# A change to a kernel

A Trainium2 kernel in Tile. Each change is traced through the code before it is run; then its result is given, and at the end why.

## The inputs

From the reference program:

~~~python
D_MODEL = 1024
BATCH = 1
SEQ = 256
DEPTH = 2
GRID_W = 64
CTX_LEN = 256
N_MIXERS = 2
CHUNK = 64
EPS = 1e-6
N_ADA = 6
M_HEADS = 4
M_DV = D_MODEL // M_HEADS
M_DK = M_DV // 2
M_CONV = 3
M_QK = M_HEADS * M_DK
M_V = M_HEADS * M_DV
M_PROJ = 2 * M_QK + 2 * M_V + 4 * M_HEADS
H_HEADS = 8
H_DK = 128
H_DV = D_MODEL // H_HEADS
H_K = H_HEADS * H_DK
H_V = H_HEADS * H_DV
H_PROJ = 3 * H_K + 2 * H_V
N_EXPERTS = 16
N_GROUPS = 4
E_PER_GROUP = N_EXPERTS // N_GROUPS
TOP_K = 2
D_EXPERT = 512
N_MLSTM = (DEPTH + 1) // 2
N_HGRN = DEPTH // 2
kernel_name = 'hybrid_mlstm_hgrn2_moe_dit'
_drawn_inputs = setup_inputs
def setup_inputs(seed: int = 0) -> dict:
    key = jax.random.key(seed)
    ks = iter(jax.random.split(key, 32))
    f32 = jnp.float32
    def w(shape, fan_in, scale=1.0):
        return (scale * fan_in ** -0.5) * jax.random.normal(next(ks), shape, f32)
    def gain(shape):
        return 1.0 + 0.05 * jax.random.normal(next(ks), shape, f32)
    def small(shape, s=0.02):
        return s * jax.random.normal(next(ks), shape, f32)
    forget_base = jnp.linspace(3.0, 6.0, M_HEADS, dtype=f32)
    zeros_h = jnp.zeros((M_HEADS,), f32)
    gate_base = jnp.concatenate([zeros_h, forget_base, zeros_h, forget_base])
    return {
        'x': jax.random.normal(next(ks), (BATCH, SEQ, D_MODEL), f32),
        'c': jax.random.normal(next(ks), (BATCH, D_MODEL), f32),
        'ctx': jax.random.normal(next(ks), (BATCH, CTX_LEN, D_MODEL), f32),
        'c_ctx': jax.random.normal(next(ks), (D_MODEL,), f32),
        'ada_w': w((DEPTH, D_MODEL, N_ADA * D_MODEL), D_MODEL, 0.5),
        'ada_b': small((DEPTH, N_ADA * D_MODEL)),
        'norm_mix_g': gain((DEPTH, D_MODEL)),
        'norm_ffn_g': gain((DEPTH, D_MODEL)),
        'final_g': gain((D_MODEL,)),
        'm_w_in': w((N_MLSTM, D_MODEL, M_PROJ), D_MODEL),
        'm_conv_w': w((N_MLSTM, M_CONV, 2 * M_QK), M_CONV),
        'm_conv_b': small((N_MLSTM, 2 * M_QK)),
        'm_gate_b': gate_base + small((N_MLSTM, 4 * M_HEADS), 0.1),
        'm_head_g': gain((N_MLSTM, M_V)),
        'm_w_out': w((N_MLSTM, M_V, D_MODEL), M_V),
        'h_w_in': w((N_HGRN, D_MODEL, H_PROJ), D_MODEL),
        'h_lower_bounds': small((DEPTH, 2 * H_K), 0.1),
        'h_head_g': gain((N_HGRN, H_V)),
        'h_w_out': w((N_HGRN, H_V, D_MODEL), H_V),
        'router_w': w((D_MODEL, N_EXPERTS), D_MODEL),
        'router_bias': small((N_EXPERTS,), 0.01),
        'e_w_gate': w((DEPTH, N_EXPERTS, D_MODEL, D_EXPERT), D_MODEL),
        'e_w_up': w((DEPTH, N_EXPERTS, D_MODEL, D_EXPERT), D_MODEL),
        'e_w_down': w((DEPTH, N_EXPERTS, D_EXPERT, D_MODEL), D_EXPERT),
    }
def setup_inputs(seed=0):
    import zlib
    import numpy as np
    out = dict(_drawn_inputs(seed))
    spreads = {}
    factors = {'m_conv_b': 8.0, 'm_head_g': 3.044, 'h_lower_bounds': 8.0, 'h_head_g': 2.81}
    for name, (base, spread) in spreads.items():
        noise = np.random.default_rng([zlib.crc32(name.encode()), seed]).standard_normal(out[name].shape)
        drawn = base * np.exp(spread * noise) if base else spread * noise
        out[name] = __import__('jax').numpy.asarray(drawn.astype(out[name].dtype))
    for name, factor in factors.items():
        out[name] = (out[name] * factor).astype(out[name].dtype)
    return out
~~~

## The kernel

This version passes the check below. Parts that the changes do not touch are left out, as marked.

~~~python
import math
from contextlib import ExitStack
import concourse.bass as bass
import concourse.tile as tile
from concourse import mybir
from concourse.masks import make_identity
import concourse._compat as _compat
def _warn_once_fixed(msg, *args, **kwargs):
    kwargs.pop("level", None)
_compat.warn_once_per_call_stack = _warn_once_fixed
_compat.log.warn_once_per_call_stack = _warn_once_fixed
FT = mybir.dt.float32
FR = mybir.dt.float32r
I32 = mybir.dt.int32
U32 = mybir.dt.uint32
AF = mybir.ActivationFunctionType
OP = mybir.AluOpType
# ... lines 18 to 23 left out
NE = 16
# ... lines 25 to 29 left out
class Net:
    def __init__(self, tc, st):
# ... lines 32 to 36 left out
        self.wk = st.enter_context(tc.tile_pool(name="wk", bufs=2))
        self.ps = st.enter_context(tc.tile_pool(name="ps", bufs=2, space=PSUM))
# ... lines 39 to 41 left out
        self.queue, self.limit, self.later = [], None, []
# ... lines 43 to 53 left out
        return self.ps.tile(list(shape), FT, name=tag, tag=tag, bufs={"mm": 4, "s": 2, "bc": 2}[tag])
# ... lines 55 to 79 left out
    def done(self, n=1):
        self.free += n
        self.pump()
# ... lines 83 to 94 left out
    def prep_unit(self, pool=False):
        key, fn, last = self.units.pop(0)
# ... lines 97 to 121 left out
        for _ in range(n):
# ... lines 123 to 168 left out
    def ada0_bias(self):
        nc = self.nc
        ab = self.ab0 = self.wk.tile([128, 512], FT, name="ab", tag="ab", bufs=2)
# ... lines 172 to 175 left out
    def ada0(self, norm):
        nc, ab = self.nc, self.ab0
# ... lines 178 to 198 left out
    def ada_bias(self, l, g):
        nc = self.nc
        ab = self.wk.tile([128, 512], FT, name="ab", tag="ab", bufs=2)
# ... lines 202 to 206 left out
    def ada(self, l, g, ahead=None):
        nc = self.nc
        ab = self.bias.pop(0)
# ... lines 210 to 257 left out
        return self.wk.tile([128, 256], mybir.dt.bfloat16, name="junk", tag="junk", bufs=1)[:, 0:n]
# ... lines 259 to 268 left out
    def normT(self, l, S, cols=False, dg=None):
# ... lines 270 to 286 left out
        def first(i, k2, f):
# ... lines 288 to 310 left out
        last = None
        for c, g in enumerate(todo):
# ... lines 313 to 316 left out
            last = new
            if early and g[0] == 1 or g is todo[-1]:
                second(*last)
                last = None
# ... lines 321 to 366 left out
    def gates(self, p):
# ... lines 368 to 371 left out
        F = F[0:36]
# ... lines 373 to 411 left out
    def m_proj(self, h, hT, out, ys=None):
        nc, mp = self.nc, self.mp
        if ys is None:
            ys = []
# ... lines 416 to 425 left out
        for _ in self.tok_proj(hT, range(4), ps):
# ... lines 427 to 429 left out
        for y in ys:
            nc.scalar.activation(y, y, AF.Silu)
        nc.vector.tensor_scalar(ys[0], ys[0], 128.0 ** -0.5, None, op0=OP.mult)
        out[:] = [ys[0], ys[1], V]
# ... lines 434 to 443 left out
    def m_core(self, h, q, k, V, H):
        nc, mp = self.nc, self.mp
        nm, Wt, pos = [], [], ({}, {})
        for d in range(2):
            b = self.psum("bc", [128, 512])
# ... lines 449 to 454 left out
            Wt.append(mp.tile([128, 10, 128], FT, name=f"W{d}", tag=f"W{d}"))
        for s in range(4):
            if s % 2 == 0:
                yield
            S = self.psum("s", [128, 512])
            nc.tensor.matmul(S, k[:, s * 128:(s + 1) * 128], q, start=True, stop=True)
            for d in range(2):
                W = Wt[d]
# ... lines 463 to 466 left out
                for r0, r1 in self.runs([t for t in ts if t != s]):
                    nc.scalar.activation(W[:, at[r0]:at[r0] + r1 - r0],
                                         nm[d][0][:, r0 * 128:r1 * 128].rearrange("p (a b) -> p a b", b=128),
                                         AF.Exp, bias=a)
                nc.scalar.activation(W[:, at[s]], nm[d][1][:, s], AF.Exp, bias=a)
                for r0, r1 in self.runs(ts):
                    x = W[:, at[r0]:at[r0] + r1 - r0]
                    nc.vector.tensor_tensor(x, x, S[:, r0 * 128:r1 * 128].rearrange("p (a b) -> p a b", b=128),
                                            op=OP.mult)
        for t in range(4):
            if t % 2 == 0:
                yield
# ... lines 479 to 493 left out
    def gate(self, H, hT, js, heads, u):
# ... lines 495 to 498 left out
        for _ in self.tok_proj(hT, js, ps):
            yield
        r = self.rstd([H[:, i, u * 256 + b * n:u * 256 + (b + 1) * n] for i in range(len(js)) for b in range(m)], n)
        gs = []
        for p in ps:
            gs.append(self.wk.tile([128, 512], FT, name="og", tag="t2"))
            nc.scalar.activation(gs[-1], p, AF.Sigmoid)
        yield
# ... lines 507 to 512 left out
    def gates_silu(self, H, hT):
# ... lines 514 to 517 left out
        for u in range(4):
            ps = []
            for _ in self.tok_proj(hT, (2, 3), ps):
                yield
            if u == 0:
                r = self.rsqrt(sums(0, 6), 1.0 / 128, 12)
            g = self.wk.tile([128, 2, 2, 128], FT, name="og", tag="t2")
# ... lines 525 to 527 left out
            if u == 3:
                r = self.rsqrt(sums(6, 8), 1.0 / 128, 4)
                yield
# ... lines 531 to 534 left out
    def readout(self, H, nj, gcol, out, cols=False):
# ... lines 536 to 539 left out
        for k in range(KT):
            if k == KT // 2:
                yield
            p = self.psum("bc", [128, 512])
# ... lines 544 to 552 left out
    def out_proj(self, ro, yT, S, g, l, side):
# ... lines 554 to 559 left out
        for u in range(4):
            x = slice(u * 256, (u + 1) * 256)
            ps = []
            for i, _ in enumerate(self.tok_proj(yT, range(nj), ps)):
                if u == 0:
                    next(ro, None)
# ... lines 566 to 569 left out
            for j in range(nj):
                t = self.wk.tile([128, 512], FT, name="upd", tag="t3")[:, 0:256]
# ... lines 572 to 578 left out
    def router_T(self, S, u):
# ... lines 580 to 582 left out
        for k in range(2):
            p = self.psum("bc")
# ... lines 585 to 594 left out
    def hgrn_consts(self):
# ... lines 596 to 616 left out
        sx, tx = [self.wk.tile([128, 512], I32, name=n, tag="t2")[:, 0:128] for n in ("sx", "tx")]
# ... lines 618 to 621 left out
        for a in range(7):
            v.tensor_scalar(tx, sx, a, None, op0=OP.arith_shift_right)
            for j in range(2):
                v.tensor_scalar(self.lm[:, a, j], tx, 1, None, op0=OP.is_equal)
        self.one255 = self.ones[:, 0:1].to_broadcast([128, 255])
    def h_chunk(self, w_in, h):
        src = w_in.rearrange("(k p) n -> p k n", p=128)
        self.add(("h", h), [(slice(a * 128, (a + 1) * 128), src[:, :, a * D + h * 128:a * D + (h + 1) * 128])
                            for a in range(3)], (KT, 384))
    def h_proj(self, h, hT, out):
        nc, hq = self.nc, self.hq
        v = nc.vector
        X = hq.tile([128, 2, 512], FT, name="X", tag="X", bufs=2)
        T = hq.tile([128, 3, 256], FT, name="T", bufs=2)
        Kc = hq.tile([128, 2, 256], FT, name="Kc", bufs=1)
        q = hq.tile([128, 256], FT, name="q", bufs=2)
        out[:] = [X, T, Kc, q]
        for a in range(3):
# ... lines 640 to 642 left out
            for k in range(KT):
                self.mm3(p[:, n0:], [x[:, k] for x in u], [x[:, k, n0:] for x in hT], k == 0, k == KT - 1)
                if a and k == 3:
                    yield
            if a == 0:
                nc.scalar.activation(q, p[:, 256:], AF.Sigmoid)
                v.tensor_tensor(q, p[:, 256:], q, op=OP.mult)
                yield
                continue
            d = a - 1
            om, l1 = self.oml[:, d, h:h + 1], self.lbm1[:, d, h:h + 1]
            s = self.wk.tile([128, 512], FT, name="sgm", tag="t2")
            nc.scalar.activation(s, p, AF.Sigmoid, scale=-1.0)
            f = self.wk.tile([128, 512], FT, name="fc", tag="t3")
            nc.scalar.activation(f[:, 0:256], s[:, 0:256], AF.Identity, scale=l1, bias=1.0)
            nc.scalar.activation(T[:, d], s[:, 256:], AF.Identity, scale=l1, bias=1.0)
            nc.scalar.activation(X[:, d, 0:256], s[:, 256:], AF.Copy, scale=om)
            if d == 0:
                nc.gpsimd.tensor_copy(T[:, 2], T[:, 0])
            P = f[:, 256:512]
            if d == 0:
                v.memset(P[:, 255:256], 1.0)
                v.tensor_tensor_scan(P[:, 254::-1], f[:, 255:0:-1], self.one255, 1.0, op0=OP.mult, op1=OP.mult)
            else:
                v.memset(P[:, 0:1], 1.0)
                v.tensor_tensor_scan(P[:, 1:256], f[:, 0:255], self.one255, 1.0, op0=OP.mult, op1=OP.mult)
            v.scalar_tensor_tensor(Kc[:, d], s[:, 0:256], om, P, op0=OP.mult, op1=OP.mult)
            v.tensor_tensor(X[:, 1 - d, 256:], q, T[:, d], op=OP.mult)
            yield
    def h_core(self, h, pr, I, O):
        nc, hq = self.nc, self.hq
        v = nc.vector
        X, T, Kc, q = pr
        hs = slice(h * 128, (h + 1) * 128)
        A = hq.tile([128, 2, 256], FT, name="A", bufs=2)
        Ad = view(A, 0, [[384, 2], [1, 128]])
        kqs, tl = {}, [T]
        def prep(a):
            hh = 1 << a
            nb = 256 // hh
            T = tl[-1]
# ... lines 684 to 686 left out
            v.tensor_tensor(view(X, 0, [[512 + hh, 2], [2 * hh, nb], [1, hh]]),
                            view(X, 0, [[512 + hh, 2], [2 * hh, nb], [1, hh]]),
                            view(T, 1, [[nb - 1, 2], [2, nb], [0, hh]]), op=OP.mult)
            T2 = hq.tile([128, 3 * 128], FT, name="T2", bufs=2)
            v.tensor_tensor(T2[:, 0:3 * nb // 2], view(T, 0, [[2, 3 * nb // 2]]), view(T, 1, [[2, 3 * nb // 2]]),
                            op=OP.mult)
            tl.append(T2)
        def score(k_, q_):
            p = self.psum("s", [128, 2, 128])
            for j in range(2):
                t = slice(j * 128, (j + 1) * 128)
# ... lines 698 to 705 left out
        p = self.psum("bc")
# ... lines 707 to 715 left out
        yield
        p = self.psum("bc")
# ... lines 718 to 728 left out
        yield
# ... lines 730 to 733 left out
        yield
# ... lines 735 to 738 left out
        T = tl[-1]
        qs = hq.tile([128, 2, 256], FT, name="qs", bufs=1)
        v.tensor_scalar(qs[:, 0, 128:], X[:, 1, 384:512], T[:, 0:1], None, op0=OP.mult)
        v.tensor_scalar(qs[:, 1, 0:128], X[:, 0, 256:384], T[:, 3:4], None, op0=OP.mult)
        nc.scalar.activation(qs[:, 0, 0:128], X[:, 1, 256:384], AF.Copy)
        nc.scalar.activation(qs[:, 1, 128:], X[:, 0, 384:512], AF.Copy)
        yield
        p5, p6 = level(5), level(6)
        p = self.psum("bc", [128, 2, 128])
# ... lines 748 to 752 left out
        yield
        for j in range(2):
            p = self.psum("bc", [128, 2, 128])[:, 0]
            t = slice(j * 128, (j + 1) * 128)
# ... lines 757 to 762 left out
    def moe_consts(self, router_w, router_bias):
# ... lines 764 to 769 left out
        it = self.wk.tile([128, 512], I32, name="it", tag="t2")
# ... lines 771 to 804 left out
    def route(self, l, S, side, rows):
        nc, wk, mo, v = self.nc, self.h2p, self.mo, self.nc.vector
        J = len(S)
        T = self.T = J * 128
        pi = wk.tile([128, 2, J], I32, name="pi", bufs=1)
        pb = wk.tile([128, 2, J], FT, name="pb", bufs=1)
        nc.gpsimd.iota(pi, pattern=[[T, 2], [128, J]], base=-4096, channel_multiplier=1)
# ... lines 812 to 825 left out
        if not self.chip:
            self.H2 = self.dr.tile([T, D], FT, name=f"H2_{l}")
        hs = self.hs
        def modulated(j):
# ... lines 830 to 834 left out
            if not self.chip:
# ... lines 836 to 839 left out
        bc = lambda a: a[:, None, :].to_broadcast([128, J, NE])
        sel = wk.tile([128, J, NE], FT, name="sel", bufs=1)
        v.tensor_tensor(sel, s, bc(self.rb), op=OP.add)
# ... lines 843 to 894 left out
        qi = wk.tile([128, 2, J], I32, name="qi", bufs=1)
        qs = wk.tile([128, 2, J], I32, name="qs", bufs=1)
        with nc.allow_low_precision(reason="whole numbers below 2^13"):
            v.tensor_reduce(qi, x, axis=AX.X, op=OP.add)
        self.pos = mo.tile([128, 2, J], FT, name="pos", bufs=1)
        v.tensor_copy(self.pos, qi)
        x0 = self.pickM(0, 0, self.pickP(0, 0))
# ... lines 902 to 907 left out
        self.x0 = self.xpose(x0, 0)
# ... lines 909 to 914 left out
        for k, j in kj:
            v.tensor_scalar(A[:, k, j], self.iotaS, sf[:, k, j:j + 1], None, op0=OP.is_equal)
            v.tensor_scalar(B[:, k, j], self.iotaC, cf[:, k, j:j + 1], pb[:, k, j:j + 1], op0=OP.is_equal, op1=OP.mult)
        yield
        for k, j in kj:
            nc.tensor.matmul(p2[:, 0], A[:, k, j], B[:, k, j], start=(k, j) == kj[0], stop=(k, j) == kj[-1])
        ix = mo.tile([128, 2, NE * 8], I32, name="slotix", bufs=1)
        f0 = hp.tile([128, 128], FT, name="f0")
        f1 = hp.tile([128, 128], FT, name="f1")
        v.tensor_scalar(f0, p2[:, 0], float(T - 4096), -2.0 * T, op0=OP.is_ge, op1=OP.mult)
# ... lines 925 to 928 left out
        NB = T // 64
        fl = wk.tile([1, NB, NE], FT, name="flf", bufs=1)
        self.fl = mo.tile([1, NB, NE], I32, name="fl", bufs=1)
        self.lv = mo.tile([1, NE], I32, name="lv", bufs=1)
        self.anym = mo.tile([1, 1], I32, name="anym", bufs=1)
        v.tensor_tensor(fl, p[0:1, None, 64:64 + NE].to_broadcast([1, NB, NE]), self.blk[:, :NB], op=OP.is_gt)
        v.tensor_tensor(self.lv, fl[:, 1], fl[:, 2], op=OP.add)
        with nc.allow_low_precision(reason="zero or one"):
            v.tensor_reduce(self.anym, fl[:, self.NP], axis=AX.X, op=OP.max)
        v.tensor_copy(self.fl, fl)
        fh = wk.tile([1, NB, NE], FT, name="fhf", bufs=1)
        self.fh = mo.tile([1, NB, NE], I32, name="fh", bufs=1)
        v.tensor_scalar(fh, self.blk[:, :NB], 32.0, None, op0=OP.add)
        v.tensor_tensor(self.fh, p[0:1, None, 64:64 + NE].to_broadcast([1, NB, NE]), fh, op=OP.is_gt)
        self.late = mo.tile([1, 1], I32, name="late", bufs=1)
# ... lines 944 to 949 stand in the diff
            self.moves(self.gather, 0)
            for e in range(1, self.AHEAD):
                self.gather(e, 0)
            for e in range(1, self.MORE):
                self.moves(self.gather, e)
        for i in sorted(set(side)):
            for k, j in kj:
                if side[j] == i:
                    v.tensor_scalar(B[:, k, j], self.iotaC, cf[:, k, j:j + 1], w[:, k, j:j + 1], op0=OP.is_equal,
                                    op1=OP.mult)
        yield
        for i in sorted(set(side)):
            sj = [(k, j) for k, j in kj if side[j] == i]
            for k, j in sj:
                nc.tensor.matmul(p2[:, 1 + i], A[:, k, j], B[:, k, j], start=(k, j) == sj[0], stop=(k, j) == sj[-1])
            nc.scalar.activation(self.sw[:, i], p2[:, 1 + i], AF.Copy)
    NP, AHEAD, MORE = 3, 3, 2
    def moe_tiles(self, late=False):
        nc = self.nc
# ... lines 969 to 979 stand in the diff
        if self.chip:
            self.xg = [tiles("xa", 2), *[tiles("xb", 1)] * 2]
            self.tokens(self.mo.tile([128, self.T], I32, name="it2", bufs=1))
            return
        self.xg = [tiles("xa", self.AHEAD + 1), tiles("xb", self.MORE + 1), tiles("xc", self.MORE + 1)]
        for x in sum(self.xg, []):
            nc.gpsimd.memset(x, 0.0)
    def tokens(self, t):
        self.it2 = t
        self.nc.gpsimd.iota(t, pattern=[[2, self.T]], base=0, channel_multiplier=0)
    def xtile(self, e, b):
        return self.xg[b][e % len(self.xg[b])]
    def ytile(self, e, b):
        return self.yt[b][e % len(self.yt[b])]
    def gather(self, e, b, x=None):
        nc = self.nc
        a = e * 8 + b
        nc.gpsimd.indirect_dma_start(
            out=self.xtile(e, b) if x is None else x, out_offset=None,
            in_=self.H2.rearrange("t (h c) -> (t h) c", h=2),
            in_offset=bass.IndirectOffsetOnAxis(ap=self.ix[:, 0, a:a + 1], axis=0),
            bounds_check=2 * self.T - 1, oob_is_err=False)
    def scatter(self, e, b):
        c = e * 8 + b
        self.nc.gpsimd.memset(self.spacer, 0.0)
        i = self.nc.gpsimd.indirect_dma_start(
            out=self.F[self.l].rearrange("t (h c) -> (t h) c", h=2),
            out_offset=bass.IndirectOffsetOnAxis(ap=self.ix[:, 1, c:c + 1], axis=0),
            in_=self.ytile(e, b), in_offset=None,
            bounds_check=4 * self.T - 1, oob_is_err=False)
        for x in self.scat:
            self.tc.declare_no_dep(i.ins, x.ins, reason="rows of other tokens or choices")
        self.scat.append(i)
    def pickP(self, e, b):
        v, J = self.nc.vector, self.T // 128
        t = self.pos
        if e or b:
            t = self.wk.tile([128, 2, J], FT, name="pt")
            v.tensor_scalar(t, self.pos, -512.0 * e - 64.0 * b, None, op0=OP.add)
        E = self.wk.tile([128, 512], FT, name="pe", tag="ab")[:, 0:J * 128].rearrange("p (k s) -> p k s", s=64)
        v.tensor_tensor(E, self.iotaS[:, None, 0:64].to_broadcast([128, 2 * J, 64]),
                        t.rearrange("p k j -> p (k j)")[:, :, None].to_broadcast([128, 2 * J, 64]), op=OP.is_equal)
        P = E[:, 0:J]
        v.tensor_tensor(P, P, E[:, J:], op=OP.add)
        return P
    def pickM(self, e, b, P):
        p = self.psum("s" if b else "bc")
        J = self.T // 128
        for j in range(J):
            for h in range(2):
                self.nc.tensor.matmul(p[64 * h:64 * h + 64], P[:, j], self.hs[j][:, h * 512:(h + 1) * 512], start=j == 0,
                                      stop=j == J - 1)
# ... lines 1032 to 1045 stand in the diff
        g = 32 if few else 64
        n = 8 * g
        for k in range(KT):
            if mid and k == KT // 2:
                next(mid)
            x = xT[:, k % 4, (k // 4) * 64:(k // 4) * 64 + g]
# ... lines 1052 to 1058 stand in the diff
    def downT(self, a, arm=0):
        nc = self.nc
        pt = self.psum("s" if arm else "bc")
# ... lines 1062 to 1098 stand in the diff
        return self.tc.Switch({eng[x][0]: eng[x][1].value_load(f, min_val=0, max_val=n - 1) for x in engines}, n)
    def moves(self, move, e, engines="g"):
        for arm in self.arms(self.lv[:, e:e + 1], 3, engines):
            for b in range(1, 1 + arm):
                move(e, b)
# ... lines 1104 to 1125 stand in the diff
                after(j)
    def more(self, W, e, b):
        if b >= self.T // 64:
            return
        for arm in self.arms(self.fl[:, b, e:e + 1], 2, "gpav"):
            if arm == 1:
                if W is None:
                    W = []
                    for i, w in enumerate(self.ew):
                        n = w.shape[2]
                        t = self.slot(("x", "x", "z" if self.chip else "y")[i]).rearrange("p (k n) -> p k n", n=n)
                        self.nc.gpsimd.dma_start(t, w[e].rearrange("(k p) f -> p k f", p=128))
                        W.append(t)
                x, y = self.xg[2][0], self.yt[2][0]
                if self.chip:
                    x = self.pickM(2, 2, self.pickP(e, b))
                else:
                    self.gather(e, b, x)
                a = self.gate_up(W, self.xpose(x, 1), 1)
                self.weigh(self.downM(W, self.downT(a, 1), True), e, b, y)
                self.combine(e, b, y)
                self.more(W, e, b + 1)
    def blocks(self, W, e, b, t):
        if b + 1 == self.NP:
            self.finish(W, e, b, t)
            return
        for arm in self.arms(self.fl[:, b + 1, e:e + 1], 2, "pav"):
            if arm == 0:
# ... lines 1154 to 1208 stand in the diff
        for i in range(3 * NE):
            e, m = divmod(i, 3)
            w = (wg, wu, wd)[m][l, e]
            n = w.shape[1]
            self.add(("e", l, e, m), [(slice(0, n), r(w))], (4096 // n, n), ("ppppxxy", "ppppxxzz")[l][i % (7 + l)])
        if l in self.F:
            T = self.F[l].shape[0] // 2
            for c in range(T // 256):
                self.add(("F", l, c), [(slice((2 * j + k) * D, (2 * j + k + 1) * D),
                                        self.F[l][k * T + (2 * c + j) * 128:k * T + (2 * c + j + 1) * 128][:, None, :])
                                       for j in range(2) for k in range(2)], (1, 4096))
    def zero_rows(self, l):
        z = self.wk.tile([128, 512], FT, name="z", tag="t3")
        self.nc.gpsimd.memset(z, 0.0)
        o = self.F[l].rearrange("(p r) (h c) -> p (r h) c", p=128, c=512)
        self.nc.scalar.dma_start(o, z[:, None, :].to_broadcast(list(o.shape)))
    def moe_layer(self, l, S, side, pools, ew):
        nc = self.nc
        J = len(S)
        chip = self.chip = l not in self.F
        self.T = J * 128
        self.ew = [w[l] for w in ew]
        with ExitStack() as ph:
            self.mo = ph.enter_context(self.pool(f"mo{l}", 2))
            self.wx["x"] = ph.enter_context(self.pool(f"wx{l}", SLOTS["x"]))
            if chip:
                self.wx["z"] = ph.enter_context(self.pool(f"wz{l}", SLOTS["z"]))
            self.l, self.S = l, S
            with self.pool(f"h2{l}", 1, "right") as self.h2p:
                rows, self.g2 = {}, {}
                for i in sorted(set(side)):
                    rows[3, i] = self.row(l, i, 3, self.h2p.tile([128, D], FT, name=f"r3{i}"), nc.sync)
                    t = self.g2[i] = self.mo.tile([128, 512], FT, name=f"g2{i}", bufs=1)
                    for h in range(2):
                        nc.sync.dma_start(t[64 * h:64 * h + 64], self.MD[l][i, 5 * D + h * 512:5 * D + (h + 1) * 512]
# ... lines 1244 to 1249 stand in the diff
                next(route)
                experts = self.experts(l, route)
                next(experts)
            if not chip:
                pools.close()
            self.ml = ph.enter_context(self.pool(f"ml{l}", 1))
            if not chip:
                self.wx["y"] = ph.enter_context(self.pool(f"wy{l}", SLOTS["y"], "right"))
            self.moe_tiles(late=True)
            for _ in experts:
                pass
            self.done(3)
            fs = None
# ... lines 1263 to 1269 stand in the diff
                        self.moves(self.combine, NE - 1, "pv")
                    for arm in self.arms(self.anym, 2, "gpav"):
                        if arm == 1:
                            for e in range(NE):
                                self.more(None, e, self.NP)
            if chip:
                self.last()
            nc.scalar.preload_act_table(AF.Sqrt)
            self.warm(3)
            rs = []
            dg = None if chip else self.wk.tile([128, J, 128], FT, name="dg", tag="t3")
            def after(j):
                if j > 1 or j == 1 and chip:
                    i = 2 * len(rs)
                    r = self.rstd(S[i:i + 2], D, [self.xg[not chip][1].bitcast(mybir.dt.bfloat16)] * 2)
                    for k in range(0 if chip else 2):
                        nc.vector.tensor_scalar(dg[:, i + k], self.ident, r[:, k:k + 1], None, op0=OP.mult)
                    rs.append(r)
# ... lines 1288 to 1291 left out
            self.combine(NE - 1, 0, P=P, before=None if chip else before, after=after)
            if chip:
                self.last(rs[0])
                pools.close()
            else:
                self.done(J // 2)
            self.wx = {}
            return dg
def weave(main, others):
    for _ in main:
        for o in list(others):
            if next(o, others) is others:
                others.remove(o)
def body(tc, x, c, ctx, c_ctx, ada_w, ada_b, norm_mix_g, norm_ffn_g, final_g, m_w_in, m_conv_w, m_conv_b, m_gate_b,
# ... lines 1306 to 1308 left out
    with ExitStack() as st:
# ... lines 1310 to 1318 left out
        for h in range(5):
            for a in range(4):
                if h < 4 and a == (1, 2, 2, 2)[h]:
                    if h < 3:
                        n.m_chunk(m_w_in[0], h + 1)
                    else:
                        n.col_chunk(("mo", 0), m_w_in[0], 2048)
                n.ada_chunk(*ada[h], a, ada_w)
        n.col_chunk(("mo", 1), m_w_in[0], 2560)
# ... lines 1328 to 1340 left out
        S = [SS[j // 2][:, j % 2] for j in range(4)]
        rr = ExitStack()
        with ExitStack() as ph:
# ... lines 1344 to 1358 left out
            next(vl)
            n.limit = 1
# ... lines 1361 to 1364 left out
            n.limit = None
            n.pump()
            for _ in vl:
                pass
# ... lines 1369 to 1374 left out
            for h in range(2):
                n.add_units(("mo", h), n.tok_units(0) + n.tok_units(256))
# ... lines 1377 to 1380 left out
            next(nt)
# ... lines 1382 to 1388 left out
            for a in range(4):
                next(a0)
                if a == 1:
                    us += [n.unit() for _ in range(3)]
# ... lines 1393 to 1398 left out
                next(a0)
                if a == 0:
                    n.warm(1)
                next(nt)
                if a == 0:
                    n.warm(1)
                next(nt)
# ... lines 1406 to 1408 left out
            next(tail[0])
# ... lines 1410 to 1412 left out
            for _ in range(2):
                n.prep_unit(True)
            gt = n.gates(ps[0])
            next(gt)
            ys = [n.m_conv(0, a, ps[1 + a]) for a in range(2)]
            n.moe_consts(router_w, router_bias)
            cores = []
            for h in range(4):
# ... lines 1421 to 1423 left out
                weave(n.m_proj(h, hT, o, ys if h == 0 else None), tail + cores)
                if h == 0:
                    cores = [gt]
                for cr in tail + cores:
                    for _ in cr:
                        pass
# ... lines 1430 to 1433 left out
            for u in range(4):
                g = n.gate(H, hT, range(4), 4, u)
                for _ in range(2):
                    next(g)
                    for cr in tail + cores:
                        next(cr, None)
                if u == 1:
                    for cr in tail + cores:
                        for _ in cr:
                            pass
                if u == 3:
                    next(g)
# ... lines 1446 to 1448 left out
                    next(ro)
                for _ in g:
                    pass
# ... lines 1452 to 1463 left out
        n.limit = next(i for i, e in enumerate(n.plan) if e[0][0] == "F")
        dg = n.moe_layer(0, S, (0, 0, 1, 1), rr, (e_w_gate, e_w_up, e_w_down))
        rr = ExitStack()
        with ExitStack() as ph:
# ... lines 1468 to 1480 left out
            for i, _ in enumerate(n.normT(1, S, True, dg=dg)):
# ... lines 1482 to 1484 left out
            I = n.hp.tile([128, 4, D], FT, name="I", tag="H")
            H = SS[0]
            for u in range(4):
                ps = []
                for _ in n.tok_proj(hT, range(4), ps):
                    pass
# ... lines 1491 to 1501 left out
            for _ in range(9):
                next(gs)
                for cr in cores:
                    next(cr, None)
# ... lines 1506 to 1511 left out
            next(ro)
            for _ in gs:
                pass
# ... lines 1515 to 1526 left out
        def last(r=None):
            fg = [n.xg[k][0] for k in (0, 1)]
            if r is None:
# ... lines 1530 to 1532 left out
            for h in range(2):
                x = slice(h * 512, (h + 1) * 512)
# ... lines 1535 to 1539 left out
        n.last = last
# ... lines 1541 to 1544 left out
def kernel(**inputs):
    import numpy as _np
    import concourse.bacc as _bacc
    from concourse.bass_utils import run_bass_kernel_spmd as _run
# ... lines 1549 to 1559 left out
~~~

## The check

Each version is built for the chip and then run in the instruction-level simulator with its race detector on. The run must end, and the outputs must be finite and agree with the reference within bounds. A version can fail by a data race, a semaphore race, a deadlock, NaN or inf, wrong values, a read of memory that it has not written, or a refusal by the build. The simulator fills memory that was never written with NaN and refuses most reads of bytes that still belong to an earlier tile. Tile gives a tile its slot at its first write; tiles of one tag take their slots in the order in which the code first writes them, while other ready work may be reordered; a deadlock over slots is found when the kernel is built.

## Change 1, to the kernel above

~~~diff
--- before.py
+++ after.py
@@ -944,6 +944,13 @@
         v.tensor_tensor(self.late, self.fl[:, 1, NE - 1:], self.anym, op=OP.max)
         self.tk = mo.tile([128, NE * 8], FT, name="tk", bufs=1)
         v.tensor_scalar(self.tk, ix[:, 0], self.half, None, op0=OP.subtract)
+        if self.chip:
+            self.tkp = mo.tile([128, 2, NE // 2], FT, name="tkp", bufs=1)
+            first = self.tk.rearrange("p (i s b) -> p s i b", s=2, b=8)[:, :, :, 0]
+            for h in range(2):
+                for o in range(2):
+                    r = slice(64 * o, 64 * o + 64)
+                    nc.gpsimd.tensor_copy(self.tkp[r, h], first[r, h ^ o])
         self.sw = mo.tile([128, 2, 128], FT, name="sw", bufs=1)
         self.scat = []
         if not self.chip:
@@ -969,11 +976,12 @@
         if late:
             if self.chip:
                 v = [self.spare[:, i, h * 512:(h + 1) * 512] for i in range(2) for h in range(2)]
-                self.yt = [v[:2], v[2:3], v[3:]]
+                self.yp = v[:2], v[2:]
+                self.yt = [v] + [[self.ml.tile([128, 512], FT, name=f"y{i}")] for i in "bc"]
             else:
                 tiles = lambda name, n: [self.ml.tile([128, 512], FT, name=f"{name}{i}") for i in range(n)]
                 self.yt = [tiles("ya", 3), tiles("yb", 2), tiles("yc", 1)]
-            for x in sum(self.yt[1:], []):
+            for x in sum(self.yt, []):
                 nc.gpsimd.memset(x, 0.0)
             return
         tiles = lambda name, n: [self.mo.tile([128, 512], FT, name=f"{name}{i}", bufs=1) for i in range(n)]
@@ -1032,14 +1040,17 @@
         x = self.xtile(e, b)
         self.nc.scalar.activation(x, p, AF.Copy)
         return x
-    def xpose(self, x, b):
+    def xpose(self, x, b, xT=None):
         nc = self.nc
         p = self.psum("s" if b else "bc")
         for q in range(4):
             nc.tensor.transpose(p[:, q * 128:(q + 1) * 128], x[:, q * 128:(q + 1) * 128], self.ident)
-        xT = (self.ml if b else self.mo).tile([128, 4, 128], FT, name=f"xT{b}", bufs=1 if b else 2)
+        if xT is None:
+            xT = self.xT(b)
         nc.scalar.activation(xT.rearrange("p a b -> p (a b)"), p, AF.Copy)
         return xT
+    def xT(self, b):
+        return (self.ml if b else self.mo).tile([128, 4, 128], FT, name="xTb" if b else "xT", bufs=1 if b else 2)
     def gate_up(self, W, xT, arm=0, few=False, mid=None):
         nc = self.nc
         p = self.psum("s" if arm else "mm")
@@ -1052,7 +1063,8 @@
             for i in range(0, 128, g):
                 nc.tensor.matmul(p[i:i + g, 0:n], x, W[i // 64][:, k, i * 8 % 512:i * 8 % 512 + n],
                                  start=k == 0, stop=k == KT - 1)
-        a = (self.ml if arm else self.mo).tile([64, 512], FT, name=f"sg{arm}", bufs=1)[:, 0:n]
+        a = (self.ml.tile([64, 512], FT, name="sg") if arm else
+             self.wk.tile([128, 512], FT, name="sg", tag="ab")[0:64])[:, 0:n]
         nc.scalar.activation(a, p[0:64, 0:n], AF.Silu)
         nc.vector.tensor_tensor(a, a, p[64:128, 0:n], op=OP.mult)
         return a
@@ -1062,37 +1074,50 @@
         n = a.shape[1] // 128
         for f in range(n):
             nc.tensor.transpose(pt[:, f * 64:(f + 1) * 64], a[:, f * 128:(f + 1) * 128], self.ident[:64, :64])
-        aT = (self.ml.tile([128, 256], FT, name=f"aT{arm}") if arm else
+        aT = (self.ml.tile([128, 256], FT, name="aTb") if arm else
               self.wk.tile([128, 512], FT, name="aT", tag="t2"))[:, 0:64 * n].rearrange("p (a b) -> p a b", a=n)
         nc.scalar.activation(aT, pt[:, 0:64 * n].rearrange("p (a b) -> p a b", a=n), AF.Copy)
         return aT
-    def downM(self, W, aT, arm=False):
+    def downM(self, W, aT, arm=False, swap=False, mid=None):
         p = self.psum("s" if arm else "mm")
         few = aT.shape[1] == 2
         g = 32 if few else 64
-        n = 8 * g
+        n, m = 8 * g, 128 // g
         for f in range(4):
+            if mid and f == 2:
+                mid()
             x = aT[:, f % 2, f // 2 * 32:f // 2 * 32 + 32] if few else aT[:, f]
-            for i in range(128 // g):
-                self.nc.tensor.matmul(p[g * i:g * i + g, 0:n], x, W[2][:, f, i * n:(i + 1) * n],
-                                      start=f == 0, stop=f == 3)
+            for i in range(m):
+                o = (i + swap * m // 2) % m * n
+                self.nc.tensor.matmul(p[g * i:g * i + g, 0:n], x, W[2][:, f, o:o + n], start=f == 0, stop=f == 3)
         return p
     def weigh(self, p, e, b, y=None, few=False):
         v = self.nc.vector
         c = e * 8 + b
-        y = self.ytile(e, b) if y is None else y
-        part = [(slice(64 * h, 64 * h + 32), slice(256 * q, 256 * q + 256), slice(64 * h + 32 * q, 64 * h + 32 * q + 32))
-                for h in range(2) for q in range(2)] if few else [(slice(0, 128), slice(0, 512), slice(0, 128))]
+        swap = self.swap(e, b)
+        if y is None:
+            ys = [self.yp[e // 2 % 2][h ^ swap] for h in range(2)] if self.chip and b == 0 else [self.ytile(e, b)] * 2
+        else:
+            ys = [y] * 2
+        if few:
+            part = [(slice(64 * h, 64 * h + 32), slice(256 * q, 256 * q + 256),
+                     slice(64 * h + 32 * q, 64 * h + 32 * q + 32)) for h in range(2) for q in range(2)]
+        else:
+            rs = (slice(0, 128),) if ys[0] is ys[1] else (slice(0, 64), slice(64, 128))
+            part = [(r, slice(0, 512), r) for r in rs]
         z = self.wk.tile([128, 512], FT, name="ze", tag="t3") if 0 in self.g2 else None
+        g = self.g2x if swap else self.g2[1]
         for r, x, o in part:
-            q = p[o, 0:x.stop - x.start]
-            v.scalar_tensor_tensor(y[r, x], q, self.sw[r, 1, c:c + 1], self.g2[1][r, x], op0=OP.mult, op1=OP.mult)
+            q, y = p[o, 0:x.stop - x.start], ys[r.start // 64]
+            v.scalar_tensor_tensor(y[r, x], q, self.sw[r, 1, c:c + 1], g[r, x], op0=OP.mult, op1=OP.mult)
             if 0 in self.g2:
                 v.scalar_tensor_tensor(z[r, x], q, self.sw[r, 0, c:c + 1], self.g2[0][r, x], op0=OP.mult, op1=OP.mult)
         if 0 in self.g2:
             for h in range(0, 128, 64) if few else (0,):
                 r = slice(h, h + 32) if few else slice(0, 128)
                 v.tensor_tensor(y[r], y[r], z[r], op=OP.add)
+    def swap(self, e, b):
+        return bool(self.chip and b == 0 and e % 2)
     def arms(self, f, n, engines):
         nc = self.nc
         eng = dict(g=(ET.Pool, nc.gpsimd), p=(ET.PE, nc.tensor), a=(ET.Activation, nc.scalar), v=(ET.DVE, nc.vector))
@@ -1104,22 +1129,33 @@
     def choice(self, e, b):
         c = e * 8 + b
         if self.chip:
-            P = self.mo.tile([128, self.T], FT, name="cl" if e == NE - 1 and b == 0 else "ch", bufs=1)
+            P = self.ml.tile([128, self.T], FT, name="cb")
         else:
             P = self.xtile(e + 1, b)[:, 0:self.T] if b < self.NP else self.xg[1][2][:, 0:self.T]
         self.nc.vector.tensor_scalar(P, self.it2, self.tk[:, c:c + 1], None, op0=OP.is_equal)
         return P
+    def choices(self, i):
+        Ps = [self.ml.tile([128, self.T], FT, name=f"c{h}") for h in range(2)]
+        for h in range(2):
+            self.nc.vector.tensor_scalar(Ps[h], self.it2, self.tkp[:, h, i:i + 1], None, op0=OP.is_equal)
+        return Ps
     def combine(self, e, b, y=None, P=None, before=None, after=None):
         nc = self.nc
-        y = self.ytile(e, b) if y is None else y
-        P = self.choice(e, b) if P is None else P
+        two = type(P) is list
+        if not two:
+            y = self.ytile(e, b) if y is None else y
+            P = self.choice(e, b) if P is None else P
         for j, s in enumerate(self.S):
             if before:
                 before(j)
             for h in range(2):
                 p = self.psum("s" if b else "mm")
-                o = slice(64 * h, 64 * h + 64)
-                nc.tensor.matmul(p, P[o, j * 128:(j + 1) * 128], y[o], start=True, stop=True)
+                t = slice(j * 128, (j + 1) * 128)
+                if two:
+                    nc.tensor.matmul(p, P[h][:, t], self.yp[e // 2 % 2][h], start=True, stop=True)
+                else:
+                    o = slice(64 * h, 64 * h + 64)
+                    nc.tensor.matmul(p, P[o, t], y[o], start=True, stop=True)
                 x = s[:, h * 512:(h + 1) * 512]
                 nc.vector.tensor_tensor(x, x, p, op=OP.add)
             if after:
@@ -1154,55 +1190,72 @@
                 self.finish(W, e, b, t)
             else:
                 x = self.pickM(e, b + 1, self.pickP(e, b + 1)) if self.chip else self.xtile(e, b + 1)
-                x = self.xpose(x, b + 1)
+                xT = self.xT(b + 1)
+                self.finish(W, e, b, t, mid=lambda: self.xpose(x, b + 1, xT))
                 for many in self.arms(self.fh[:, b + 1, e:e + 1], 2, "pav"):
-                    a2 = self.gate_up(W, x, b + 1, not many)
-                    self.finish(W, e, b, t)
-                    t2 = self.downT(a2, b + 1)
+                    t2 = self.downT(self.gate_up(W, xT, b + 1, not many), b + 1)
                     if many:
                         self.blocks(W, e, b + 1, t2)
                     else:
                         self.finish(W, e, b + 1, t2, True)
-    def finish(self, W, e, b, t, few=False):
-        self.weigh(self.downM(W, t, b > 0), e, b, few=few)
+    def finish(self, W, e, b, t, few=False, mid=None):
+        self.weigh(self.downM(W, t, b > 0, self.swap(e, b), mid), e, b, few=few)
         if self.chip and b:
             self.combine(e, b)
+    def fetch(self, e):
+        if e + self.AHEAD < NE:
+            self.gather(e + self.AHEAD, 0)
+        if e + self.MORE < NE:
+            self.moves(self.gather, e + self.MORE)
     def experts(self, l, route):
         nc, chip = self.nc, self.chip
         nxt = self.x0
         for e in range(NE):
-            xT = nxt
+            xT, last = nxt, e == NE - 1
             W = [self.take(("e", l, e, i)) for i in range(3)]
+            P = C = None
             if chip:
-                P = self.pickP(e + 1, 0) if e + 1 < NE else None
-                C = self.choice(e - 1, 0) if e else None
-            a = self.gate_up(W, xT, mid=None if e else route)
+                if not last:
+                    P = self.pickP(e + 1, 0)
+                if e and e % 2 == 0:
+                    C = self.choices(e // 2 - 1)
+            else:
+                if e:
+                    self.fetch(e)
+                if last:
+                    self.limit = None
+                    self.tokens(self.xg[0][1].bitcast(I32)[:, 0:self.T])
+            nxt = None if last else self.xT(0)
+            def run(few):
+                a = self.gate_up(W, xT, few=few, mid=None if e else route)
+                if e == 0:
+                    next(route, None)
+                    yield
+                if not last:
+                    x = self.pickM(e + 1, 0, P) if chip else self.xtile(e + 1, 0)
+                if C:
+                    self.combine(e - 2, 0, P=C)
+                if not chip and not last:
+                    self.xpose(x, 0, nxt)
+                t = self.downT(a)
+                if chip and not last:
+                    self.xpose(x, 0, nxt)
+                if few:
+                    self.finish(W, e, 0, t, True)
+                else:
+                    self.blocks(W, e, 0, t)
             if e == 0:
-                next(route, None)
-                yield
-            if chip:
-                x = self.pickM(e + 1, 0, P) if e + 1 < NE else None
-                if e:
-                    self.combine(e - 1, 0, P=C)
-                t = self.downT(a)
-                nxt = self.xpose(x, 0) if e + 1 < NE else None
-                self.blocks(W, e, 0, t)
-                if e + 1 < NE:
-                    self.done(3)
-                continue
-            if e + self.AHEAD < NE:
-                self.gather(e + self.AHEAD, 0)
-            if e + self.MORE < NE:
-                self.moves(self.gather, e + self.MORE)
-            if e == NE - 1:
-                self.limit = None
-                self.tokens(self.xg[0][1].bitcast(I32)[:, 0:self.T])
-            if e + 1 < NE:
-                nxt = self.xpose(self.xtile(e + 1, 0), 0)
-            self.blocks(W, e, 0, self.downT(a))
-            if e + 1 < NE:
-                self.scatter(e, 0)
-                self.moves(self.scatter, e)
+                yield from run(False)
+                if not chip:
+                    self.fetch(e)
+            else:
+                for many in self.arms(self.fh[:, 0, e:e + 1], 2, "pav"):
+                    for _ in run(not many):
+                        pass
+            if not last:
+                if not chip:
+                    self.scatter(e, 0)
+                    self.moves(self.scatter, e)
                 self.done(3)
     def moe_chunks(self, l, wg, wu, wd):
         r = lambda w: w.rearrange("(k p) f -> p k f", p=128)
@@ -1244,6 +1297,10 @@
                                           .partition_broadcast(64))
                 if not chip:
                     self.limit = next(i for i, e in enumerate(self.plan) if e[0] == ("F", l, 0))
+                if chip:
+                    self.g2x = self.mo.tile([128, 512], FT, name="g2x", bufs=1)
+                    for h in range(2):
+                        nc.gpsimd.tensor_copy(self.g2x[64 * h:64 * h + 64], self.g2[1][64 - 64 * h:128 - 64 * h])
                 self.pump()
                 self.moe_tiles()
                 route = self.route(l, S, side, rows)
@@ -1263,7 +1320,7 @@
             if not chip:
                 fs = [self.take(("F", l, c))[:, 0].rearrange("p (j k d) -> p j k d", j=2, k=2) for c in range(J // 2)]
                 fs = [f[:, j] for f in fs for j in range(2)]
-            P = self.choice(NE - 1, 0)
+            P = self.choices(NE // 2 - 1) if chip else self.choice(NE - 1, 0)
             for arm in self.arms(self.anym if chip else self.late, 2, "gpav"):
                 if arm == 1:
                     if not chip:
~~~

### Trace

1. Hunks in order.
- route: on chip, adds `self.tkp` [128,2,8], four GpSimd copies from `self.tk`.
- moe_tiles: `yp` = two pairs of `spare` views; `yb`, `yc` in `ml`; memset of all `yt`.
- xpose/xT: destination may be passed in; tags become `xT` (mo, 2 slots) and `xTb` (ml, 1).
- gate_up: arm 0's `sg` moves to wk tag `ab`; other arms share ml `sg`.
- downT/downM/weigh: shared `aTb`, column swap, mid hook, `ys` pair, `g2x`.
- choice/choices/combine: tags `cb`, `c0`, `c1`; 128-row contraction over two experts.
- blocks/finish/fetch/experts: finish before gate_up; a Switch on `fh[:,0,e]` for each expert after the first.
- moe_layer: `g2x`; final `P` from `choices(7)`.

2. Pair layout. Does each `yp` half hold matching rows? Expert 0, no swap: rows 0:64 of p are columns 0:512 and go to `yp[0][0]`; rows 64:128 are columns 512:1024 and go to view 1. Expert 1, swap, m=2: `o = (i + 1) % 2 * 512`, so rows 0:64 hold half 1 and `h ^ swap` sends them to view 1; rows 64:128 hold half 0, to view 0. View 0 is then [expert 0, expert 1] and view 1 is [expert 1, expert 0]. `first[r, h ^ o]` gives h=0: even, odd; h=1: odd, even. They match. Old `choice` matched `tk` rows of both halves against the same `it2`, so rows 64:128 repeat the slots' tokens; the regrouping is sound.

3. Few with swap. m=4, n=256: i=0,1 take columns 512 and 768, i=2,3 take 0 and 256. `part` reads p rows 0:32 into x 0:256 and rows 32:64 into 256:512, row 0 of view 1: half 1. `g2x` rows 0:64 are `g2[1][64:128]`, also half 1. `sw` is by slot and row, equal in both halves as used before. Correct.

4. Never-written rows. With few, rows 32:64 of each `yp` half are not written. `for x in sum(self.yt, [])` includes all four `v` views on chip and `ya` off chip, so they are zeros or an earlier expert's finite values. Unfilled slots get an index outside the token range, so their `P` entries are zero; the middle of that index construction is left out. The memset runs in `moe_tiles(late=True)`, after the experts' first yield and before the first weigh.

5. Parity over trips. e=2: `choices(0)`, `combine(0)` reads `yp[0]`; weigh(2) writes `yp[1]`. e=4: combine(2) reads `yp[1]`, weigh writes `yp[0]`. e=14: combine(12) reads `yp[0]`; weigh(14), (15) write `yp[1]`. Final: `choices(7)`, `e // 2 % 2` = 1. Every pair is combined once, before reuse. Is an odd expert's block b>0 affected? `swap(e, b)` is False there and `cb` is used with `ytile`; correct.

6. New operands. `tkp` copies stay on one partition range. `g2x` copies move 64 partitions up and down on GpSimd, SBUF to SBUF, start partitions 0 and 64. The Trainium skill says a GpSimd core works on its own 16 partitions for ordinary compute, and does not give a rule refusing different start partitions of input and output. Source `g2[1]` is filled by DMA just before, and Tile orders it. This one remains a small risk.

7. The many/few arm. `fh = blk + 32`, so `fh[:,0,e]` asks whether the expert holds more than 32 tokens. Arm 0 gives `many`=0, `run(True)`; no blocks are needed then. Arms run on "pav"; does any instruction inside use Pool? pickM, xpose, downT, weigh and combine use PE, ACT and DVE; `fetch`, `scatter` and `done` stand outside. Both arms write the same `nxt`, made before the Switch, so the next expert's read is defined on either path. `self.take` stays outside too.

8. Slots of `ab` (2). Per expert: pe(e+1), then sg(e), then pe(e,1) in the inner arm. pe(e+1) is read by pickM, sg by downT, both traced before the inner pickP. Even if pe(e+1) is held to the Switch's end, sg frees one slot. At e=0 pe(1) and sg are both live over the yield; what the left-out route lines hold under `ab` is not shown.

9. `xT` (2 slots): xT(e) and `nxt`; xT(e-1) was last read in the preceding Switch. `c0`, `c1` (1 slot each): written before the Switch at e, read inside it, rewritten two experts later.

10. Shared one-slot `xTb`, `sg`, `aTb`. Formerly the names carried the block number. Block 1: xTb written by the mid of block 0's finish; read by gate_up in both many arms; only then does `blocks(W, e, 1, t2)` run, whose mid writes xTb for block 2. aTb(1) is read by finish(e,1) in both fl arms, before downT(2). sg(1) ends in downT(1). So program order leaves no live overlap, because finish now precedes gate_up. One doubt: the outer tile's last access is inside a Switch, and the inner arm reuses its slot. If the release were put off to the Switch's end, the build would find a deadlock. The printed lines do not settle this; by dependence, every accessor precedes the new first write.

11. PSUM. `mid()` at f==2 puts transposes in an "s" bank while downM accumulates in "mm" (b=0) or the other "s" slot (b=1). The two-slot "s" ring: pickM's bank is evacuated to x by ACT before the transposes need it; downM holds the second. The transposes do not touch the accumulating bank, so its `has_written` bits survive, since the Trainium skill's PSUM page limits a first-matmul clear to its own bank. `combine` with two lists contracts 128 rows from partition 0 for both operands; legal.

12. Off-chip order. `fetch(e)` now precedes gate_up: gather(e+3) writes xg[0][(e-1)%4], last read in expert e-2's xpose; gather(e+2, b) writes slot (e-1)%3, last read in expert e-1's blocks. At e=15 `tokens` uses xg[0][1], holding expert 13; expert 15's x was transposed at e=14. `choice(15,0)` uses slot 0, expert 12's. For e=0 fetch follows run; F's `H2` rows are written before both, in `route`. All close.

13. Space. Layer 1 on chip: mo gains g2x 2048+tkp 64 and loses sg0 2048, ch and cl 2×1024: -1984 bytes. ml gains yb, yc 4096 and c0, c1, cb 3072, and loses xT2 2048, sg2 2048, aT2 1024: +2048. Net about 64 bytes; the total cannot be formed, but the growth is tiny.

14. Weighing. No index, layout or lifetime fault appears. The riskiest new access is the nested reuse of `xTb` and `aTb`; the line that closes it in trace order is `self.finish(W, e, b, t, mid=lambda: self.xpose(x, b + 1, xT))` standing before the inner gate_up and downT. Lesser doubts are the release point inside nested arms and the shifted GpSimd copy. The forecast is a pass, with a build deadlock as the main alternative.

Verdict before the run: it passes the check (chance of passing: 66 in 100).

### Result

The version deadlocked.

~~~text
DeadlockException: Deadlock detected!
Tile xTb_3881 (needed by I-3867, BassTileSwitchBlock from kernel.py::1188) is waiting for a slot of tag 'xTb' (without tag= or offset=, a tile's tag is its name) of pool 'ml0' (bufs=1); all of that tag's slots are held by xTb_3696.
If the tiles on a line above must be live at the same time, raise bufs= for their tag or give some of them another tag.
  line 1613, in kernel: with tile.TileContext(nc) as tc:
~~~

## Trying a fix

Step 10's doubt is the fault. `xTb_3696` is block 1's `xT`, read in both arms of the `fh` Switch, so it is held until that Switch ends. Its `many` arm calls `blocks(W, e, 1, t2)`, whose `fl` Switch, I-3867 at line 1188, needs block 2's `xTb_3881`. The shared name with `bufs=1` set this off. `aTb` repeats the slip: block 1's `t` is read in both `fl` arms while block 2's `downT` is nested in one. `sg` ends before the nested Switch. Block 2 needs its own slot for both tiles. Restoring names would add 3072 bytes to `ml`; `wk` already has room: `t3` holds only a passing `ze`, and `t2` only block 0's `aT`.

~~~diff
--- before.py
+++ after.py
@@ -1051,4 +1051,6 @@
         return xT
     def xT(self, b):
+        if b == 2:
+            return self.wk.tile([128, 4, 128], FT, name="xTc", tag="t3")
         return (self.ml if b else self.mo).tile([128, 4, 128], FT, name="xTb" if b else "xT", bufs=1 if b else 2)
     def gate_up(self, W, xT, arm=0, few=False, mid=None):
@@ -1075,5 +1077,5 @@
         for f in range(n):
             nc.tensor.transpose(pt[:, f * 64:(f + 1) * 64], a[:, f * 128:(f + 1) * 128], self.ident[:64, :64])
-        aT = (self.ml.tile([128, 256], FT, name="aTb") if arm else
+        aT = (self.ml.tile([128, 256], FT, name="aTb") if arm == 1 else
               self.wk.tile([128, 512], FT, name="aT", tag="t2"))[:, 0:64 * n].rearrange("p (a b) -> p a b", a=n)
         nc.scalar.activation(aT, pt[:, 0:64 * n].rearrange("p (a b) -> p a b", a=n), AF.Copy)
~~~

`NP` is 3, so blocks 1 and 2 no longer share an `xT` or `aT` tag. At the deepest point `t3` holds `xTc` and one `ze`, and `t2` holds the `aT` tiles of blocks 0 and 2: two of two slots each. Both tags already hold 2048-byte tiles, so no space is added. What remains is a fault hidden behind the first: five nested Switches, `nxt` first written inside arms, or layer 1's space and shifted copies. A pass is more likely than not. Chance of passing: 72 in 100.

The patched version deadlocked.

~~~text
DeadlockException: Deadlock detected!
Tile aT_3968 (needed by I-3743, BassTileSwitchBlock from kernel.py::1197) is waiting for a slot of tag 't2' of pool 'wk' (bufs=2); only 1 of that tag's slots is held (by aT_3653), but this control-flow block can't start until as many are free as its body uses.
If the tiles on a line above must be live at the same time, raise bufs= for their tag or give some of them another tag.
  line 1615, in kernel: with tile.TileContext(nc) as tc:
~~~

### A second try, on top of the first

The first try cured `xTb` but its patch fell short: as the message puts it, this Switch can't start until as many slots are free as its body uses. Line 1197, shifted by two, is block 1's `fh` Switch, I-3743. Its body has block 2's `aT` once per arm of the nested block 2 `fh` Switch, so it wants both `t2` slots, one likely `aT_3968`; `aT_3653` of block 0 is live over it. `xTc` in `t3` may fail likewise beside `ze`. By the same rule `pickP(e + 1, 0)` before layer 1's expert Switch holds one `ab` slot over the nested `fl` Switch, while the body of that one uses both. Program order already separates the uses of `xT` and `aT` in blocks 1 and 2, so one lasting tile each, made once, needs no slot inside a Switch. `pickP` belongs in `run`, where `pickM` ends it before the nested Switch.

~~~diff
--- before.py
+++ after.py
@@ -982,5 +982,7 @@
                 tiles = lambda name, n: [self.ml.tile([128, 512], FT, name=f"{name}{i}") for i in range(n)]
                 self.yt = [tiles("ya", 3), tiles("yb", 2), tiles("yc", 1)]
-            for x in sum(self.yt, []):
+            self.xTb = self.ml.tile([128, 4, 128], FT, name="xTb")
+            self.aTb = self.ml.tile([128, 256], FT, name="aTb")
+            for x in sum(self.yt, []) + [self.xTb, self.aTb]:
                 nc.gpsimd.memset(x, 0.0)
             return
@@ -1051,7 +1053,5 @@
         return xT
     def xT(self, b):
-        if b == 2:
-            return self.wk.tile([128, 4, 128], FT, name="xTc", tag="t3")
-        return (self.ml if b else self.mo).tile([128, 4, 128], FT, name="xTb" if b else "xT", bufs=1 if b else 2)
+        return self.xTb if b else self.mo.tile([128, 4, 128], FT, name="xT", bufs=2)
     def gate_up(self, W, xT, arm=0, few=False, mid=None):
         nc = self.nc
@@ -1077,5 +1077,5 @@
         for f in range(n):
             nc.tensor.transpose(pt[:, f * 64:(f + 1) * 64], a[:, f * 128:(f + 1) * 128], self.ident[:64, :64])
-        aT = (self.ml.tile([128, 256], FT, name="aTb") if arm == 1 else
+        aT = (self.aTb if arm else
               self.wk.tile([128, 512], FT, name="aT", tag="t2"))[:, 0:64 * n].rearrange("p (a b) -> p a b", a=n)
         nc.scalar.activation(aT, pt[:, 0:64 * n].rearrange("p (a b) -> p a b", a=n), AF.Copy)
@@ -1216,8 +1216,6 @@
             xT, last = nxt, e == NE - 1
             W = [self.take(("e", l, e, i)) for i in range(3)]
-            P = C = None
+            C = None
             if chip:
-                if not last:
-                    P = self.pickP(e + 1, 0)
                 if e and e % 2 == 0:
                     C = self.choices(e // 2 - 1)
@@ -1230,4 +1228,5 @@
             nxt = None if last else self.xT(0)
             def run(few):
+                P = self.pickP(e + 1, 0) if chip and not last else None
                 a = self.gate_up(W, xT, few=few, mid=None if e else route)
                 if e == 0:
~~~

Block 2's writes to `xTb` and `aTb` follow block 1's last reads in program order, so Tile orders them and no slot is wanted. Over block 0's `fl` Switch only `aT` stays in `t2`, and the body makes no other tile of that tag; `ab` and `t3` have nothing held. The tiles fill the same 3072 bytes of `ml` as before. Left open are `nxt`, written first inside a Switch with one `xT` slot free, layer 1's space and the shifted copies. A pass is somewhat more likely. Chance of passing: 70 in 100.

The patched version passed the check.

The pass confirms that one lasting `xTb` and `aTb` remove both deadlocks; the patched version was not run on a chip. It cures the fault for the check. The first try's "`wk` already has room" was wrong for `t2`: one slot was free there and the Switch needed more. How a body's slots are counted over its arms, `xTc` beside `ze`, and the `ab` reading behind the `pickP` move stay untested; no run tried that move alone. `pickP(e + 1, 0)` gives up its place before the expert Switch; `sg` needs no mending.

## Why change 1 failed

Tile schedules a conditional block as one unit and releases a tile after all its accessors. A tile written before a Switch and read in its arms therefore keeps its slot until that Switch ends. Before the change, `f"xT{b}"` and `f"aT{arm}"` gave each block its own slot.

The second run adds a condition, in its message's words: this control-flow block can't start until as many slots of the tag are free as its body uses. One free slot of `t2` was too few while block 0's `aT` stayed live over block 1's `fh` Switch. A free slot beside a live tile can thus fall short even where the tiles inside the body are never live together, as with block 2's `aT`, made once in each of two arms.

A lasting tile, first written by the `memset` in `moe_tiles(late=True)`, already has its slot before any of these Switches starts. What remains is the order of reads and writes on its bytes, and that follows the program.

On a chip. The build stops while the instructions are being ordered, so no program exists and nothing reaches a chip.

The trace in hindsight. Step 10 went wrong. It found the exact doubt, "If the release were put off to the Switch's end, the build would find a deadlock", then closed it with "every accessor precedes the new first write". That is trace order, not release order. It holds for one lasting tile, which is why the patched version may share the bytes, but not for two tiles that compete for a slot.

Its "So program order leaves no live overlap" is false for the slots of `xTb` and `aTb`, and step 14 repeats the error where it lets the order of `finish` close the nested reuse.

What step 10 says of `sg` holds: it is written and read within one arm, and it stays a tile per use in the patched version.

Step 8 counted the slots of `ab` one tile at a time and did not ask how many the Switch needs free before it starts. No run shows whether `ab` would have failed.

Step 12's "F's `H2` rows" is wrong: `H2` is its own DRAM tile, `H2_{l}`.

To carry over. When a change merges tile names into one tag, check whether a tile written outside a Switch is read in its arms while those arms, or a Switch nested in them, need a new tile of the same tag; with one slot that is a deadlock. Order of reads inside the arm does not free the slot. With more slots, check also that the tiles live over the Switch but unused in its body leave as many as its whole body uses.
